# A change to a kernel

A Trainium2 kernel in Tile for eight cores. Each change is traced through the code before it is run; then its result is given, and at the end why.

## The inputs

From the reference program:

~~~python
D_MODEL = 1024
BATCH = 1
SEQ = 512
DEPTH = 2
MIX_WIDTH = D_MODEL
CONV_WIDTH = MIX_WIDTH // 2
ATT_WIDTH = MIX_WIDTH - CONV_WIDTH
HEAD_DIM = 64
N_ATT_HEADS = ATT_WIDTH // HEAD_DIM
N_CONV_GROUPS = CONV_WIDTH // HEAD_DIM
CONV_K = 3
N_MEM = 256
N_XHEADS = 4
XHEAD_DIM = D_MODEL // N_XHEADS
D_FF = 2816
Q_BLOCK = 128
EPS = 1e-6
IN_COLS = 3 * CONV_WIDTH + 3 * ATT_WIDTH + N_ATT_HEADS
SPLITS = [CONV_WIDTH, 2 * CONV_WIDTH, 3 * CONV_WIDTH,
          3 * CONV_WIDTH + ATT_WIDTH, 3 * CONV_WIDTH + 2 * ATT_WIDTH,
          3 * CONV_WIDTH + 3 * ATT_WIDTH]
kernel_name = "hybrid_conv_fox_macaron_memxattn"
_drawn_inputs = setup_float32
def setup_float32(seed: int = 0) -> dict:
    key = jax.random.key(0)
    ks = jax.random.split(key, 24)
    f32 = jnp.float32
    def w(k, shape, fan_in):
        return jax.random.normal(k, shape, f32) * (fan_in ** -0.5)
    def gain(k, shape):
        return 1.0 + 0.1 * jax.random.normal(k, shape, f32)
    return {
        "x": jax.random.normal(ks[0], (BATCH, SEQ, D_MODEL), f32),
        "mem": jax.random.normal(ks[1], (BATCH, N_MEM, D_MODEL), f32),
        "g_ffn1": gain(ks[2], (DEPTH, D_MODEL)),
        "w_ffn1_gu": w(ks[3], (DEPTH, D_MODEL, 2 * D_FF), D_MODEL),
        "w_ffn1_down": w(ks[4], (DEPTH, D_FF, D_MODEL), D_FF),
        "g_mix": gain(ks[5], (DEPTH, D_MODEL)),
        "w_mix_in": w(ks[6], (DEPTH, D_MODEL, IN_COLS), D_MODEL),
        "w_conv": w(ks[7], (DEPTH, CONV_K, CONV_WIDTH), CONV_K),
        "b_f": 2.0 + 0.5 * jax.random.normal(ks[8], (DEPTH, N_ATT_HEADS), f32),
        "g_conv_out": gain(ks[9], (DEPTH, CONV_WIDTH)),
        "g_att_out": gain(ks[10], (DEPTH, ATT_WIDTH)),
        "w_mix_out": w(ks[11], (DEPTH, MIX_WIDTH, D_MODEL), MIX_WIDTH),
        "g_xattn": gain(ks[12], (DEPTH, D_MODEL)),
        "g_mem": gain(ks[13], (DEPTH, D_MODEL)),
        "w_xq": w(ks[14], (DEPTH, D_MODEL, D_MODEL), D_MODEL),
        "w_xkv": w(ks[15], (DEPTH, D_MODEL, 2 * D_MODEL), D_MODEL),
        "w_xo": w(ks[16], (DEPTH, D_MODEL, D_MODEL), D_MODEL),
        "g_ffn2": gain(ks[17], (DEPTH, D_MODEL)),
        "w_ffn2_gu": w(ks[18], (DEPTH, D_MODEL, 2 * D_FF), D_MODEL),
        "w_ffn2_down": w(ks[19], (DEPTH, D_FF, D_MODEL), D_FF),
        "g_final": gain(ks[20], (D_MODEL,)),
    }
def setup_float32(seed=0):
    import zlib
    import numpy as np
    out = dict(_drawn_inputs(seed))
    spreads = {}
    factors = {'g_xattn': 5.229, 'g_mem': 3.328}
    for name, (base, spread) in spreads.items():
        noise = np.random.default_rng([zlib.crc32(name.encode()), seed]).standard_normal(out[name].shape)
        drawn = base * np.exp(spread * noise) if base else spread * noise
        out[name] = __import__('jax').numpy.asarray(drawn.astype(out[name].dtype))
    for name, factor in factors.items():
        out[name] = (out[name] * factor).astype(out[name].dtype)
    return out
def setup_inputs():
    return {k: jnp.asarray(v).astype(jnp.bfloat16) for k, v in setup_float32(0).items()}
~~~

## The kernel

This version passes the check below. Parts that the changes do not touch are left out, as marked.

~~~python
import concourse.bass as bass
import concourse.tile as tile
from concourse import mybir
ACT = mybir.ActivationFunctionType
ALU = mybir.AluOpType
AX = mybir.AxisListType
F32 = mybir.dt.float32
I32 = mybir.dt.int32
BF = mybir.dt.bfloat16
H16 = mybir.dt.float16
GROUP = [list(range(8))]
EPS = 1e-6
# ... lines 13 to 15 left out
def input_shard_spec():
    gain = (None, ALL8)
    return {
        "x": (None, None, ALL8),
        "mem": (None, None, ALL8),
        "g_ffn1": gain,
        "g_mem": gain,
# ... lines 23 to 32 left out
        "w_xq": (None, None, HEAD4),
        "w_xo": (None, None, ALL8),
    }
def kernel(tc, ins, outs):
    Kernel(tc, tc.nc, ins, outs[0]).build()
# ... lines 38 to 47 stand in the diff
            d.users.append((self, lat))
# ... lines 49 to 55 stand in the diff
        return t
    def issue(self):
        for t in reversed(self.tasks):
            t.tail = sum(d for _, d in t.steps) + max((lat + u.tail for u, lat in t.users), default=0.0)
        clock, todo = {}, list(self.tasks)
        waiting = {t.index: len(t.deps) for t in todo}
        ready = [t for t in todo if not t.deps]
        while ready:
            best = None
            for t in ready:
                if t.alloc and self.slots["att" if t.alloc == "acc" else t.alloc] < (3 if t.alloc == "acc" else 1):
                    continue
                at = max((d.end + lat for d, lat in t.deps), default=0.0)
                if t.steps:
                    at = max(at, clock.get(t.steps[0][0], 0.0))
                key = (round(at, 2), t.bulk, -t.tail - LEAD * (t.stream == 0))
                if best is None or key < best[0]:
                    best = key, t, at
# ... lines 74 to 79 stand in the diff
            if t.alloc:
                self.slots["att" if t.alloc == "acc" else t.alloc] -= 1
            if t.free:
                self.slots["att" if t.free == "acc" else t.free] += 1
            t.fn()
            ready.remove(t)
            for u, _ in t.users:
                waiting[u.index] -= 1
                if not waiting[u.index]:
                    ready.append(u)
class Kernel:
    def __init__(self, tc, nc, ins, out):
        self.tc, self.nc, self.ins, self.out = tc, nc, ins, out
    def build(self):
        tc, nc = self.tc, self.nc
        ET = mybir.EngineType
        with (
            tc.sbuf_pool(name="const", bufs=1) as self.cst,
            tc.sbuf_pool(name="wts", bufs=1) as self.wp,
            tc.sbuf_pool(name="xch", bufs=1) as self.xp,
# ... lines 100 to 107 stand in the diff
                tc.collective(replica_groups=GROUP, shared_outs=[t[:] for t in self.shared], sems=NSEM) as self.cc,
                tc.manual_schedule(engines={ET.PE, ET.Activation, ET.DVE, ET.Pool, ET.SP}),
            ):
                self.nsem = 0
                self.graph()
    def graph(self):
        self.plan = Plan({"mm": 3, "att": 5})
        self.task = self.plan.task
        self.loads_second()
        st = [self.start(s) for s in range(2)]
        for l in range(2):
            st = [self.ffn(s, l, 1, st[s], 4 + l) for s in range(2)]
# ... lines 120 to 128 stand in the diff
            self.finish(s, st[s])
        self.plan.issue()
    def mm(self):
        return self.pp.tile([128, 512], F32, name="mm", tag="mm", bufs=3)
    def acc(self):
        return self.pp.tile([128, 512], F32, name="acc", tag="att", bufs=5)
    def att(self):
        return self.pp.tile([128, 512], F32, name="att", tag="att", bufs=5)
    def buffers(self):
        self.shared = []
        def buf(shape, dtype, name):
            t = self.xp.tile(shape, dtype, name=name, tag=name, bufs=1)
            self.shared.append(t)
            return t
        self.xd = [buf([128, 8, 256], H16, f"xd{s}") for s in range(2)]
        self.hd = [buf([128, 22, 256], H16, f"hd{s}") for s in range(2)]
        self.yd = [[buf([128, 4, 256], H16, f"yd{s}{i}") for i in range(2)] for s in range(2)]
        self.od = [buf([128, 8, 2, 128], H16, f"od{s}") for s in range(2)]
        self.fd = [buf([128, 2, 8, 128], H16, f"fd{s}") for s in range(2)]
        self.md = [buf([128, 8, 256], H16, f"md{l}") for l in range(2)]
        self.ss = {(n, s): buf([128, 8, 2], F32, f"ss_{n}{s}") for n in "xca" for s in range(2)}
        self.ssm = buf([128, 8, 2], F32, "ss_m")
        w = self.wp
        self.gu = [w.tile([128, 2, 8, 352], BF, name=f"gu{b}") for b in range(2)]
        self.dn = [w.tile([128, 22, 128], BF, name=f"dn{b}") for b in range(2)]
        self.wi = w.tile([128, 8, 6, 64], BF, name="wi")
        self.wf = w.tile([128, 8, 1], BF, name="wf")
        self.wmo = w.tile([128, 2, 4, 128], BF, name="wmo")
        self.wq = w.tile([128, 8, 256], BF, name="wq")
        self.wxo = w.tile([128, 8, 128], BF, name="wxo")
        self.wkv = [w.tile([128, 2, 8, 256], BF, name=f"wkv{b}") for b in range(2)]
    def constants(self):
        nc, cst = self.nc, self.cst
        self.idf = cst.tile([128, 128], F32, name="idf")
# ... lines 163 to 177 left out
        self.one_h = cst.tile([128, 128], H16, name="one_h")
        nc.vector.memset(self.one_h[:], 1.0)
        self.g = cst.tile([128, 13], F32, name="g_f32")
        nc.vector.tensor_copy(self.g[:, 0:4], self.gbf[:, 0:4])
        maskf = cst.tile([128, 128], F32, name="maskf")
# ... lines 183 to 187 left out
        self.mask = cst.tile([128, 128], BF, name="mask")
        nc.gpsimd.tensor_copy(self.mask[:], maskf[:])
        self.upper = cst.tile([128, 128], F32, name="upper")
# ... lines 191 to 195 left out
        self.onesf = cst.tile([128, 128], F32, name="onesf")
        nc.gpsimd.memset(self.onesf[:], 1.0)
        self.qsc = cst.tile([128, 1], F32, name="qsc")
# ... lines 199 to 201 left out
        for l in range(2):
            t = cst.tile([128, 514], H16, name=f"ub{l}")
            nc.gpsimd.memset(t[:], 0.0)
            self.ub.append(t)
        self.sqy = {}
        for s in range(2):
            for n in ("c", "a"):
                t = self.cst.tile([128, 256], BF, name=f"sqy_{n}{s}")
                nc.gpsimd.memset(t[:], 0.0)
                self.sqy[n, s] = t
# ... lines 212 to 222 stand in the diff
        self.last_load, self.loads, self.W = None, [], {}
        self.load_ffn(0, 1, (), flight=9)
        self.ld_small = self.load_small()
# ... lines 226 to 233 stand in the diff
        self.wcb = cst.tile([64, 2, 3], BF, name="wc_bf")
        self.wc = cst.tile([64, 2, 3], F32, name="wc")
        self.gq = cst.tile([128, 13], F32, name="gq")
        self.taps = cst.tile([128, 2, 3, 128], BF, name="taps")
        nc.gpsimd.memset(self.taps[:], 0.0)
        self.bfb = cst.tile([128, 2], BF, name="bfr")
        self.bfr = cst.tile([128, 2], F32, name="bfr32")
        def fn():
            for i, n in enumerate(("g_mix", "g_xattn", "g_ffn2")):
                nc.sync.dma_start(out=g[:, 4 + 2 * i:6 + 2 * i], in_=ins[n].rearrange("l p -> p l"))
            nc.sync.dma_start(out=g[0:64, 10:12], in_=ins["g_conv_out"].rearrange("l p -> p l"))
            nc.sync.dma_start(out=g[64:128, 10:12], in_=ins["g_att_out"].rearrange("l p -> p l"))
            nc.sync.dma_start(out=g[:, 12:13], in_=ins["g_final"].rearrange("(p o) -> p o", o=1))
            for l in range(2):
                nc.sync.dma_start(out=self.wcb[:, l, :], in_=ins["w_conv"][l, :, :].rearrange("t p -> p t"))
                nc.sync.dma_start(out=self.bfb[:, l:l + 1], in_=ins["b_f"][l, bass.ds(self.pid, 1)].partition_broadcast(128))
        def conv():
            nc.vector.tensor_copy(self.g[:, 4:13], g[:, 4:13])
            nc.vector.tensor_scalar(self.gq[:], self.g[:], 0.25, None, op0=ALU.mult)
            nc.vector.tensor_copy(self.wc[:], self.wcb[:])
            nc.vector.tensor_copy(self.bfr[:], self.bfb[:])
        def taps():
            for l in range(2):
                for k in range(3):
                    nc.gpsimd.tensor_scalar(self.taps[0:64, l, k, 0:64], self.idb[0:64, 0:64], self.wc[:, l, k:k + 1], None, op0=ALU.mult)
# ... lines 259 to 265 stand in the diff
        box = []
        def fn():
            one = self.nc.sync.dma_start(out=out, in_=in_)
            box.append(one)
            if before is not None:
                self.tc.add_manual_dep(
                    one.ins, before[1][0].ins.name,
                    mybir.DependencyInfo(mybir.DependencyClass.Sync, mybir.DependencyReason.DATA), reason="pace",
                )
        t = self.task(fn, ("SP", 0.1), ("DMA", dma), deps=[*deps, self.last_load and (self.last_load, -9.0), before and before[0]], lat=1.9)
        self.loads.append((t, box))
        self.last_load = t
        return t
    def load_ffn(self, l, which, deps, flight=2):
        ins = self.ins
        gu_d, dn_d = ins[f"w_ffn{which}_gu"], ins[f"w_ffn{which}_down"]
        b = (2 * l + which - 1) % 2
        gu, dn = self.gu[b], self.dn[b]
        for i in range(2):
            for k2 in range(4):
                t = self.load(
                    gu[:, i, 2 * k2:2 * k2 + 2, :],
# ... lines 288 to 293 stand in the diff
            t = self.load(
                dn[:, 8 * j:8 * j + n, :].rearrange("p q c -> p (q c)"),
                rows[:, 128 * j:128 * j + w, :].rearrange("r (p q) c -> r p (q c)", p=16), 0.1 * n, deps, flight)
        self.W["dn", l, which] = dn, t
    def load_mix(self, l, deps):
        ins, pid = self.ins, self.pid
        w = ins["w_mix_in"]
        self.load(self.wf[:], w[l, :, bass.ds(pid + 3072, 1)].rearrange("(k p) c -> p k c", p=128), 0.45, deps)
        for slot, src in enumerate((1, 3, 2, 4, 0, 5)):
            t = self.load(self.wi[:, :, slot, :], w[l, :, bass.ds(pid * 64 + 512 * src, 64)].rearrange("(k p) c -> p k c", p=128), 0.73, deps)
        self.W["mix", l] = t
        for i in range(2):
            t = self.load(self.wmo[:, i, :, :], ins["w_mix_out"][l, 512 * i:512 * i + 512, :].rearrange("(p q) c -> p q c", q=4), 0.39, deps)
        self.W["mo", l] = t
    def load_x(self, l, deps):
        ins = self.ins
        for k in range(0, 8, 4):
            t = self.load(self.wq[:, k:k + 4, :], ins["w_xq"][l, 128 * k:128 * k + 512, :].rearrange("(k p) c -> p k c", p=128), 0.78, deps)
        self.W["xq", l] = t
        for k in range(0, 8, 4):
            t = self.load(self.wxo[:, k:k + 4, :], ins["w_xo"][l, 128 * k:128 * k + 512, :].rearrange("(k p) c -> p k c", p=128), 0.73, deps)
        self.W["xo", l] = t
    def load_kv(self, l, deps):
        ins = self.ins
        head = self.nc.s_assert_within((self.pid >> 1) * 256, 0, 768)
        for i in range(2):
            for k in range(0, 8, 2):
                t = self.load(
                    self.wkv[l][:, i, k:k + 2, :],
                    ins["w_xkv"][l, 128 * k:128 * k + 256, bass.ds(head + 1024 * i, 256)].rearrange("(k p) c -> p k c", p=128), 0.39, deps)
        self.W["kv", l] = t
    def memory_in(self, after):
        nc, task = self.nc, self.task
        st = self.mem = {}
        def tr():
            st["ps"] = ps = self.pp.tile([128, 256], BF, name="tp", tag="att", bufs=5)
            for i in range(2):
                nc.tensor.transpose(ps[:, 128 * i:128 * i + 128], self.mo[:, i, :], self.idb[:])
        def sq():
            st["sq"] = q = self.sb.tile([128, 256], BF, name="sq", tag="sqm", bufs=1)
            nc.scalar.activation(q[:], st["ps"][:], ACT.Square)
        def msg(l):
            st[l] = m = self.sb.tile([128, 256], H16, name="msg", tag="msgm", bufs=2)
            nc.vector.tensor_scalar(m[:], st["ps"][:], self.g[:, 2 + l:3 + l], None, op0=ALU.mult)
        t = task(tr, ("PE", 0.2), alloc="att")
        a = task(sq, ("ACT", 0.31), deps=[t])
        ms = [task(lambda l=l: msg(l), ("DVE", 0.34), deps=[t]) for l in range(2)]
        done = task(lambda: None, deps=[a, *ms], free="att", lat=0.0)
        arr = self.send_sumsq(lambda: st["sq"], self.mean, self.ssm, [done], after)
# ... lines 343 to 349 stand in the diff
        def kmm(d, k0):
            if k0 == 0:
                kv["ps", d] = self.mm()
            for k in range(k0, k0 + 4):
                nc.tensor.matmul(kv["ps", d][:, 0:256], wkv[:, 0, k, 128 * d:128 * d + 128], md[:, k, :], start=k == 0, stop=k == 7)
        def kev(d):
            if d == 0:
                kv["K"] = self.xp.tile([128, 2, 256], H16, name="K", tag="K", bufs=2)
            nc.vector.tensor_mul(kv["K"][:, d, :], kv["ps", d][:, 0:256], st["rowsm"][:])
        def vmm(m, k0):
            if k0 == 0:
                kv["ps", 2 + m] = self.mm()
            for k in range(k0, k0 + 4):
                nc.tensor.matmul(kv["ps", 2 + m][:, 0:256], md[:, k, 128 * m:128 * m + 128], wkv[:, 1, k, :], start=k == 0, stop=k == 7)
        def vev(m):
            if m == 0:
                kv["V"] = self.xp.tile([128, 2, 256], H16, name="V", tag="V", bufs=2)
            nc.scalar.activation(kv["V"][:, m, :], kv["ps", 2 + m][:, 0:256], ACT.Copy, scale=st["rm"][:, m:m + 1])
# ... lines 368 to 374 stand in the diff
    def send(self, args, dma, deps, repeat="R p f -> S p R f", **kw):
        def fn():
            dst, src = args()
            sem = self.cc.sems[self.nsem]
# ... lines 379 to 385 stand in the diff
            st["ps"] = ps = self.att()
            q = sq()
            for i in range(2):
                nc.tensor.matmul(ps[:, i:i + 1], q[:, 128 * i:128 * i + 128], lhs[:], start=True, stop=True)
        def ev():
            st["sm"] = sm = self.sb.tile([128, 2], F32, name="ssm", tag="ssm", bufs=6)
            nc.vector.tensor_scalar(sm[:], st["ps"][:, 0:2], EPS / 8, None, op0=ALU.add)
        t = self.task(mm, ("PE", 0.06), deps=deps, alloc="att")
        t = self.task(ev, ("DVE", 0.07), deps=[t], free="att")
        return self.send(lambda: (ss[:], st["sm"][:]), 0.02, [t, *after], "R p t -> S p R t")
    def rstd_rows(self, ss, st, key, deps, want_rows=True, want_r=True):
        nc, task = self.nc, self.task
# ... lines 398 to 407 left out
        def mm():
            st["psr" + key] = ps = self.att()
            for i in range(2):
                nc.tensor.matmul(ps[:, 128 * i:128 * i + 128], st["h" + key][:, i:i + 1].to_broadcast([128, 128]), self.idh[:], start=True, stop=True)
        def ev():
            st["rows" + key] = rows = self.sb.tile([128, 256], F32, name="rows" + key, tag="rows" + key, bufs=2 if key in "ac" else 1)
            nc.scalar.copy(rows[:], st["psr" + key][:, 0:256])
        t = task(red, ("DVE", 0.09), deps=deps)
        r = task(pw, ("POOL", 0.66), deps=[t])
        if not want_rows:
            return r, None
        t = task(half, ("DVE", 0.07), deps=[r]) if want_r else r
        t = task(mm, ("PE", 0.13), deps=[t], alloc="att")
        return r, task(ev, ("ACT", 0.26), deps=[t], free="att", lat=0.2)
    def scaled_x(self, s, st, key, gcol, t):
# ... lines 423 to 429 stand in the diff
        def sq():
            st["sq"] = q = self.sb.tile([128, 256], BF, name="sq", tag=f"sq{s}", bufs=2)
            nc.scalar.activation(q[:], st["x"][:], ACT.Square)
        xd = self.xd[s]
        a = self.send(lambda: (xd[:], st["msg"][:]), 1.46, [m])
# ... lines 435 to 441 left out
        return self.sb.tile([128, 256], F32, name="xr", tag=f"xr{s}", bufs=2)
    def start(self, s):
        STREAM[0] = s
        nc, task, st = self.nc, self.task, {}
        def tr():
            st["ps"] = ps = self.pp.tile([128, 256], BF, name="tp", tag="att", bufs=5)
            for i in range(2):
                nc.tensor.transpose(ps[:, 128 * i:128 * i + 128], self.xo[:, 2 * s + i, :], self.idb[:])
        def ev():
            st["x"] = self.new_x(s)
            nc.vector.tensor_copy(st["x"][:], st["ps"][:])
        def msg():
            nc.scalar.activation(self.new_msg(s, st)[:], st["ps"][:], ACT.Copy, scale=self.g[:, 0:1])
        t = task(tr, ("PE", 0.2), alloc="att")
        m = task(msg, ("ACT", 0.31), deps=[t])
        t = task(ev, ("DVE", 0.34), deps=[t])
        task(lambda: None, deps=[m, t], free="att", lat=0.0)
        if s:
            m = task(lambda: None, deps=[m, (self.W["gu", 0, 1][1], -1.0)], lat=0.0)
        return (st, *self.send_x(s, st, m, t))
    def ffn(self, s, l, which, state, gcol):
        STREAM[0] = s
        nc, task = self.nc, self.task
        st, arrived, summed = state
        gu, lgu = self.W["gu", l, which]
        dn, ldn = self.W["dn", l, which]
        xd, hd = self.xd[s], self.hd[s]
        _, rows = self.rstd_rows(self.ss["x", s], st, f"x{s}", [summed], want_r=False)
        def up(j, w, h, k0):
            if k0 == 0:
                st["ps", j, h] = self.mm()
            ps = st["ps", j, h]
            for k in range(k0, k0 + 4):
                nc.tensor.matmul(ps[:w, 0:256], gu[:, h, k, 128 * j:128 * j + w], xd[:, k, :], start=k == 0, stop=k == 7)
        def gate(j, w):
            st["z", j] = z = self.sb.tile([128, 256], F32, name="gz", tag="gz", bufs=3)
            nc.vector.tensor_mul(z[:w], st["ps", j, 0][:w, 0:256], st[f"rowsx{s}"][:w])
        def tanh(j, w):
            st["th", j] = th = self.sb.tile([128, 256], F32, name="th", tag="th", bufs=3)
            nc.scalar.activation(th[:w], st["z", j][:w], ACT.Tanh, scale=0.5)
        def gated(j, w):
            st["zu", j] = zu = self.sb.tile([128, 256], F32, name="zu", tag="zu", bufs=3)
            nc.vector.tensor_mul(zu[:w], st["z", j][:w], st["ps", j, 1][:w, 0:256])
        def hidden(j, w):
            st["hid", j] = hid = self.sb.tile([128, 256], H16, name="hid", tag="hid", bufs=4)
            nc.vector.scalar_tensor_tensor(hid[:w], st["th", j][:w], 1.0, st["zu", j][:w], op0=ALU.add, op1=ALU.mult)
# ... lines 488 to 492 left out
        def scaled():
            st["dx"] = dx = self.sb.tile([128, 256], F32, name="dx", tag="dx", bufs=2)
            nc.vector.tensor_mul(dx[:], st["acc"][:, 0:256], st[f"rowsx{s}"][:])
        def residual():
# ... lines 497 to 512 stand in the diff
                "R (p q) f -> S (R p) q f", sizes={"p": 16}))
        t, self.hid_sent = None, arr[-1]
        for j in range(3):
            for i in range(8 * j, min(8 * j + 8, 22), 4):
                q = min(4, 22 - i)
                t = task(lambda i=i, q=q: down(i, q), ("PE", 0.131 * q), deps=[arr[j], ldn, t and (t, 0.0)], alloc="acc" if i == 0 else None, bulk=1)
        self.gu_done = [*self.gu_done, ups[-1]] if s else [ups[-1]]
        self.dn_done = [*self.dn_done, t] if s else [t]
        def message():
            nc.vector.scalar_tensor_tensor(self.new_msg(s, st)[:], st["dx"][:], g025, st["xg"][:], op0=ALU.mult, op1=ALU.add)
        t = sc = task(scaled, ("DVE", 0.34), deps=[t], free="acc")
        msg = None
        if gcol is not None:
            g025 = self.gq[:, gcol:gcol + 1]
            xg = self.scaled_x(s, st, "x", self.g[:, gcol:gcol + 1], st["xt"])
            msg = task(message, ("DVE", 0.4), deps=[t, xg])
        t = task(residual, ("DVE", 0.34), deps=[t, xg if gcol is not None else None])
        if s == 1:
            if (l, which) == (0, 1):
                self.load_ffn(1, 1, self.gu_done + self.dn_done)
            elif (l, which) == (0, 2):
                self.load_ffn(1, 2, self.gu_done + self.dn_done)
        if gcol is None:
            return st, sc, t
        return (st, *self.send_x(s, st, msg, t))
    def mix(self, l, states):
        nc = self.nc
        m = {}
        def shared():
            m["cn"] = self.sb.tile([128, 4], F32, name="cn", tag="cn", bufs=2)
            m["ka"] = self.sb.tile([128, 512], H16, name="ka", tag="ka", bufs=2)
            m["vt"] = self.sb.tile([128, 4, 128], H16, name="vt", tag="vt", bufs=2)
# ... lines 545 to 556 stand in the diff
        nc, task = self.nc, self.task
        st, arrived, summed = state
        wi, wf, wo = self.wi, self.wf, self.wmo
        lw, lo = self.W["mix", l], self.W["mo", l]
        xd, t0, ub = self.xd[s], 256 * s, self.ub[l]
        r, rows = self.rstd_rows(self.ss["x", s], st, f"x{s}", [summed])
        rk = f"rowsx{s}"
        def gates():
            st["psf"] = psf = self.att()
            for i in range(2):
                for k in range(8):
                    nc.tensor.matmul(psf[:, i:i + 1], xd[:, k, 128 * i:128 * i + 128], wf[:, k, :], start=k == 0, stop=k == 7)
        def small(n):
            return self.sb.tile([128, 2], F32, name=n, tag=f"{n}{s}", bufs=2)
        def g1():
            st["z"] = z = small("z")
            for i in range(2):
                nc.vector.tensor_scalar(z[:, i:i + 1], st["psf"][:, i:i + 1], st[f"rx{s}"][:, i:i + 1], self.bfr[:, l:l + 1], op0=ALU.mult, op1=ALU.add)
            st["az"] = az = small("az")
            nc.vector.scalar_tensor_tensor(az[:], z[:], -1.0, z[:], op0=ALU.mult, op1=ALU.max)
        def g2():
            st["t"] = t = small("t")
            nc.scalar.activation(t[:], st["az"][:], ACT.Exp, scale=-1.0)
        def g3():
            t, y = st["t"], small("ly")
            nc.vector.tensor_scalar(y[:], t[:], LN[3], LN[2], op0=ALU.mult, op1=ALU.add)
            nc.vector.tensor_mul(y[:], y[:], t[:])
            nc.vector.scalar_tensor_tensor(y[:], y[:], LN[1], t[:], op0=ALU.add, op1=ALU.mult)
            nc.vector.scalar_tensor_tensor(y[:], y[:], LN[0], t[:], op0=ALU.add, op1=ALU.mult)
            st["y"] = y
        def g4():
            st["ex"] = ex = small("lex")
            nc.scalar.activation(ex[:], st["y"][:], ACT.Exp, scale=-1.0)
        def g5():
            ex, t, z, y = st["ex"], st["t"], st["z"], st["y"]
            nc.vector.scalar_tensor_tensor(ex[:], t[:], 1.0, ex[:], op0=ALU.add, op1=ALU.mult)
            lf, pre = m["lf"], m["pre"]
            nc.vector.scalar_tensor_tensor(lf[:, 2 * s:2 * s + 2], ex[:], -1.0, st["zy"][:], op0=ALU.mult, op1=ALU.add)
# ... lines 595 to 602 left out
        def cum():
# ... lines 604 to 606 left out
                nc.tensor.matmul(psc[:, 0:2], self.upper[:], lf[:, 0:2], start=True, stop=False)
                nc.tensor.matmul(psc[:, 1:2], self.onesf[:], lf[:, 0:1], start=False, stop=True)
            else:
                nc.tensor.matmul(psc[:, 0:2], self.upper[:], lf[:, 2:4], start=True, stop=False)
                nc.tensor.matmul(psc[:, 0:2], self.onesf[:], m["pre"][:], start=False, stop=True)
# ... lines 612 to 624 stand in the diff
                st["ps1", h] = self.mm()
            for k in range(k0, k0 + 4):
                nc.tensor.matmul(st["ps1", h][:, 0:256], wi[:, k, 2 * h:2 * h + 2, :], xd[:, k, :], start=k == 0, stop=k == 7)
        def proj3(k0):
            if k0 == 0:
                st["ps3"] = self.mm()
            for k in range(k0, k0 + 4):
                nc.tensor.matmul(st["ps3"][:, 0:256], wi[:, k, 4:6, :], xd[:, k, :], start=k == 0, stop=k == 7)
        def rq_():
            st["rq"] = rq = self.sb.tile([128, 256], F32, name="rq", tag="rq", bufs=2)
            nc.scalar.activation(rq[:], st[rk][:], ACT.Copy, scale=self.qsc[:])
# ... lines 636 to 651 left out
        rq = task(rq_, ("ACT", 0.4), deps=[rows])
        p = task(lambda: proj1(0, 0), ("PE", 0.55), deps=[(f, 0.0)], alloc="mm")
        p = task(lambda: proj1(0, 4), ("PE", 0.55), deps=[(p, 0.0)])
        q = task(q_, ("DVE", 0.34), deps=[p, rq], free="mm")
        p = task(lambda: proj1(1, 0), ("PE", 0.55), deps=[(p, 0.0)], alloc="mm")
        p = task(lambda: proj1(1, 4), ("PE", 0.55), deps=[(p, 0.0)])
        k = task(k_, ("DVE", 0.34), deps=[p, rows, first], free="mm")
# ... lines 659 to 676 left out
        c = task(conv, ("PE", 0.4), deps=[u, self.ld_taps], alloc="att")
        c = task(conv_gate, ("DVE", 0.34), deps=[c, b], free="att")
# ... lines 679 to 696 left out
        def vexp(i):
            n = 128 * (2 * s + i + 1)
            st["e", i] = e = self.sb.tile([128, 512], H16, name="e", tag="e", bufs=3)
            st["sm", i] = sm = self.sb.tile([128, 1], F32, name="sm", tag="sm", bufs=4)
            nc.scalar.activation(e[:, 0:n], st["pss", i][:, 0:n], ACT.Exp, bias=st["nmx", i][:], accum_out=sm[:])
# ... lines 702 to 706 left out
                nc.tensor.matmul(st["pso"][:, 128 * i:128 * i + 128], m["vt"][:, j, :], st["pT", i][:, 128 * j:128 * j + 128], start=j == 0, stop=j == t)
        outs = []
        for i in range(2):
            n = 2 * s + i + 1
# ... lines 711 to 717 stand in the diff
            st["yma"] = ym = self.sb.tile([128, 256], H16, name="yma", tag="yma", bufs=2)
            nc.vector.tensor_scalar(ym[64:128, :], st["pso"][64:128, 0:256], self.g[64:128, 10 + l:11 + l], None, op0=ALU.mult)
        def att_sq():
            nc.scalar.activation(self.sqy["a", s][64:128, :], st["pso"][64:128, 0:256], ACT.Square)
        a1 = task(att_out, ("DVE", 0.4), deps=outs)
        a2 = task(att_sq, ("ACT", 0.31), deps=outs)
        task(lambda: None, deps=[a1, a2], free="acc", lat=0.0)
        ya = self.send(lambda: (self.yd[s][1][:], st["yma"][64:128, :]), 0.73, [a1], "R (p q) f -> S (R p) q f", sizes={"p": 16})
        ssa = self.send_sumsq(lambda: self.sqy["a", s], self.half, self.ss["a", s], [a2])
        _, rc = self.rstd_rows(self.ss["c", s], st, "c", [ssc], want_r=False)
        _, ra = self.rstd_rows(self.ss["a", s], st, "a", [ssa], want_r=False)
        def omm(i):
            st["psm", i] = self.mm()
# ... lines 731 to 736 left out
        def scaled():
# ... lines 738 to 744 left out
        def message():
            nc.vector.scalar_tensor_tensor(self.new_msg(s, st)[:], st["t2"][:], gcol, st["xg"][:], op0=ALU.mult, op1=ALU.add)
        o1 = task(lambda: omm(0), ("PE", 0.7), deps=[yc, lo], alloc="mm")
        o2 = task(lambda: omm(1), ("PE", 0.7), deps=[(o1, 0.0), ya], alloc="mm")
        t1 = task(part, ("DVE", 0.8), deps=[o1, rc], free="mm")
        xg = self.scaled_x(s, st, "t1", gcol, t1)
        t = task(scaled, ("DVE", 0.34), deps=[o2, ra, t1], free="mm")
# ... lines 752 to 755 left out
    def probs_T(self, st, i, blocks, t):
        nc, task = self.nc, self.task
# ... lines 758 to 762 left out
        def mm():
            st["psp", i] = psp = self.att()
            for j in range(blocks):
                nc.tensor.matmul(psp[:, 128 * j:128 * j + 128], st["e", i][:, 128 * j:128 * j + 128], st["dg", i][:], start=True, stop=True)
# ... lines 767 to 780 left out
    def xattn(self, s, l, state):
        STREAM[0] = s
        nc, task = self.nc, self.task
        st, arrived, summed = state
        wq, wo = self.wq, self.wxo
        kv, kvt = self.KV[l]
        xd, od = self.xd[s], self.od[s]
        par = (self.pid & 1) * 128
        r, _ = self.rstd_rows(self.ss["x", s], st, f"x{s}", [summed], want_rows=False)
# ... lines 790 to 808 left out
        def vexp():
            st["e", 0] = e = self.sb.tile([128, 512], H16, name="e", tag="e", bufs=3)
            st["sm", 0] = sm = self.sb.tile([128, 1], F32, name="sm", tag="sm", bufs=4)
            nc.scalar.activation(e[:, 0:256], st["pss", 0][:, 0:256], ACT.Exp, bias=st["nmx", 0][:], scale=st["ro"][:], accum_out=sm[:])
# ... lines 813 to 834 left out
        t = task(score, ("PE", 0.26), deps=[t, kvt], alloc="att")
        t = task(vmax, ("DVE", 0.55), deps=[t, ro])
        t = task(vexp, ("ACT", 0.36), deps=[t], free="att", lat=0.25)
        t = self.probs_T(st, 0, 2, t)
        t = task(pv, ("PE", 0.26), deps=[t], alloc="att")
        t = task(oev, ("ACT", 0.26), deps=[t], free="att")
        t = self.send(lambda: (od[:], st["om"][:]), 1.46, [t], "R p d t -> S p R d t")
        t = ot = task(omm, ("PE", 1.05), deps=[t, self.W["xo", l]], alloc="acc")
# ... lines 843 to 846 left out
        def message():
            nc.vector.scalar_tensor_tensor(self.new_msg(s, st)[:], st["acc"][:, 0:256], gcol, st["xg"][:], op0=ALU.mult, op1=ALU.add)
        xg = self.scaled_x(s, st, "x", gcol, st["xt"])
        msg = task(message, ("DVE", 0.34), deps=[t, xg])
        t = task(residual, ("DVE", 0.34), deps=[t, (msg, 0.0)], free="acc")
        return (st, *self.send_x(s, st, msg, t))
    def finish(self, s, state):
        STREAM[0] = s
        nc, task = self.nc, self.task
        st, dx, t = state
        xg = self.scaled_x(s, st, "x", self.g[:, 12:13], st["xt"])
        def scaled():
            st["y"] = y = self.sb.tile([128, 256], H16, name="y", tag="y", bufs=2)
            nc.vector.scalar_tensor_tensor(y[:], st["dx"][:], self.gq[:, 12:13], st["xg"][:], op0=ALU.mult, op1=ALU.add)
        def sq():
            st["sq"] = q = self.sb.tile([128, 256], BF, name="sq", tag=f"sq{s}", bufs=2)
            nc.scalar.activation(q[:], st["x"][:], ACT.Square)
        def tr():
            st["ps"] = ps = self.pp.tile([128, 2, 128], H16, name="tp", tag="att", bufs=5)
            for i in range(2):
                nc.tensor.transpose(ps[:, i, :], st["y"][:, 128 * i:128 * i + 128], self.idh[:])
# ... lines 868 to 874 stand in the diff
        fd = self.fd[s]
        b = self.send_sumsq(lambda: st["sq"], self.mean, self.ss["x", s], [b])
        a = self.send(lambda: (fd[:], st["ym"][:]), 1.46, [a], "R p t f -> S p t R f")
        r, _ = self.rstd_rows(self.ss["x", s], st, f"x{s}", [b], want_rows=False)
        def out(i):
# ... lines 880 to 892 stand in the diff
~~~

## The check

Each version is built for the chip and then run in the instruction-level simulator with its race detector on. The run must end, and the outputs must be finite and agree with the reference within bounds. A version can fail by a data race, a semaphore race, a deadlock, NaN or inf, wrong values, a read of memory that it has not written, or a refusal by the build. The simulator fills memory that was never written with NaN and refuses most reads of bytes that still belong to an earlier tile. Tile gives a tile its slot at its first write; tiles of one tag take their slots in the order in which the code first writes them, while other ready work may be reordered; a deadlock over slots is found when the kernel is built. The race detector takes semaphore waits and drains, with what follows from them, as order. Queue order serves between TensorE's matmuls and transposes, except in the row-tile case below; on another engine it does not order a compute instruction's write after an earlier compute instruction's read, whatever the distance. It also counts as data races, when nothing orders them, two engines on one PSUM bank and 32-partition quadrant, reads included; two matmuls from different row tiles of one tiling mode into one bank and quadrant; and two Pool instructions in which different Q7 cores both read or both write the same 16 partitions, the cores being counted from each operand's start partition. A wait on an engine's compute instruction covers its earlier compute instructions. Most reads of SBUF or PSUM bytes last written under another tensor's name are refused, padding included.

## Change 1, to the kernel above

~~~diff
--- before.py
+++ after.py
@@ -38,10 +38,12 @@
 STREAM = [0]
 LN = (0.997449, -0.471301, 0.225686, -0.058757)
 LEAD = 10
+LAT = {"PE": 0.2, "DVE": 0.14, "ACT": 0.17}
 class Task:
     def __init__(self, fn, steps, deps, alloc, free, lat, index):
         self.fn, self.steps, self.alloc, self.free, self.lat, self.index = fn, steps, alloc, free, lat, index
-        deps = [d if isinstance(d, tuple) else (d, d.lat) for d in deps if d is not None]
+        own = steps[0][0] if steps else None
+        deps = [d if isinstance(d, tuple) else (d, 0.02 if d.steps and own == d.steps[-1][0] != "DMA" else d.lat) for d in deps if d is not None]
         self.deps = deps
         self.users, self.tail, self.end = [], 0.0, None
         for d, lat in deps:
@@ -49,7 +51,9 @@
 class Plan:
     def __init__(self, slots):
         self.slots, self.tasks = dict(slots), []
-    def task(self, fn, *steps, deps=(), alloc=None, free=None, lat=0.13, bulk=0):
+    def task(self, fn, *steps, deps=(), alloc=None, free=None, lat=None, bulk=0):
+        if lat is None:
+            lat = LAT.get(steps[-1][0], 0.14) if steps else 0.0
         t = Task(fn, steps, deps, alloc, free, lat, len(self.tasks))
         t.stream, t.bulk = STREAM[0], bulk
         self.tasks.append(t)
@@ -74,6 +78,9 @@
             assert best is not None, "no task can run"
             _, t, at = best
             for engine, d in t.steps:
+                if engine is None:
+                    at += d
+                    continue
                 at = max(at, clock.get(engine, 0.0)) + d
                 clock[engine] = at
             t.end = at
@@ -100,8 +107,8 @@
             tc.sbuf_pool(name="work", bufs=2) as self.sb,
             tc.psum_pool(name="ps", bufs=1) as self.pp,
         ):
+            self.buffers()
             self.pid = nc.partition_id()
-            self.buffers()
             self.loads_first()
             self.constants()
             with (
@@ -120,9 +127,10 @@
             if l == 0:
                 self.memory_in([(self.hid_sent, -1.0)])
             if l == 0:
-                self.kv(0)
-                self.kv(1)
+                self.kv(0, None)
             st = self.mix(l, st)
+            if l:
+                self.kv(1, self.mix_first)
             st = [self.xattn(s, l, st[s]) for s in range(2)]
             st = [self.ffn(s, l, 2, st[s], 1 if l == 0 else None) for s in range(2)]
         for s in range(2):
@@ -212,11 +220,11 @@
     def loads_first(self):
         nc, ins, cst = self.nc, self.ins, self.cst
         self.xo = self.sb.tile([128, 4, 128], BF, name="xo", tag="xo", bufs=1)
+        self.gbf = g = cst.tile([128, 13], BF, name="g_bf")
+        gains = lambda i, n: nc.scalar.dma_start(out=g[:, 2 * i:2 * i + 2], in_=ins[n].rearrange("l p -> p l"))
         for s in range(2):
-            nc.sync.dma_start(out=self.xo[:, 2 * s:2 * s + 2, :], in_=ins["x"][0, 256 * s:256 * s + 256, :].rearrange("(i p) c -> p i c", p=128))
-        self.gbf = g = cst.tile([128, 13], BF, name="g_bf")
-        for i, n in enumerate(("g_ffn1", "g_mem")):
-            nc.scalar.dma_start(out=g[:, 2 * i:2 * i + 2], in_=ins[n].rearrange("l p -> p l"))
+            nc.scalar.dma_start(out=self.xo[:, 2 * s:2 * s + 2, :], in_=ins["x"][0, 256 * s:256 * s + 256, :].rearrange("(i p) c -> p i c", p=128))
+            gains(s, ("g_ffn1", "g_mem")[s])
         self.mo = self.sb.tile([128, 2, 128], BF, name="mo", tag="mo", bufs=1)
         nc.scalar.dma_start(out=self.mo[:], in_=ins["mem"][0, :, :].rearrange("(i p) c -> p i c", p=128))
     def loads_second(self):
@@ -226,8 +234,8 @@
         self.load_mix(0, ())
         self.load_kv(0, ())
         self.load_x(0, ())
+        self.load_ffn(0, 2, ())
         self.load_kv(1, ())
-        self.load_ffn(0, 2, ())
     def load_small(self):
         nc, ins, cst = self.nc, self.ins, self.cst
         g = self.gbf
@@ -259,7 +267,7 @@
         t = self.task(fn, ("SP", 5.0), deps=[(self.last_load, -9.0)], lat=2.5)
         self.last_load = t
         t = self.task(conv, ("DVE", 0.4), deps=[t])
-        self.ld_taps = self.task(taps, ("POOL", 1.2), deps=[t])
+        self.ld_taps = self.task(taps, ("POOL", 2.5), deps=[t])
         return t
     def load(self, out, in_, dma, deps=(), flight=2):
         before = self.loads[-flight] if len(self.loads) >= flight else None
@@ -288,6 +296,8 @@
                     gu_d[l, 256 * k2:256 * k2 + 256, bass.ds(self.pid * 352 + 2816 * i, 352)].rearrange("(k p) c -> p k c", p=128),
                     0.54, deps, flight)
         self.W["gu", l, which] = gu, t
+        if (l, which) == (0, 1):
+            self.W["first"] = [t for t, _ in self.loads]
         rows = dn_d[l, :, :].rearrange("(r x) c -> r x c", r=8)
         for j in range(3):
             w, n = (128, 8) if j < 2 else (96, 6)
@@ -343,7 +353,7 @@
         self.md_in = [self.send(lambda l=l: (self.md[l][:], st[l][:]), 1.46, [ms[l], arr]) for l in range(2)]
         self.mem_r, self.mem_rows = self.rstd_rows(self.ssm, st, "m", [arr])
         self.KV = {}
-    def kv(self, l):
+    def kv(self, l, after):
         nc, task, st = self.nc, self.task, self.mem
         wkv, md = self.wkv[l], self.md[l]
         kv = {}
@@ -368,7 +378,7 @@
         ev, b = [], None
         for fn, fe, eng, r in ((kmm, kev, "DVE", self.mem_rows), (vmm, vev, "ACT", self.mem_r)):
             for d in range(2):
-                a = task(lambda fn=fn, d=d: fn(d, 0), ("PE", 0.525), deps=[self.md_in[l], self.W["kv", l], r, b and (b, 0.0)], alloc="mm", bulk=1)
+                a = task(lambda fn=fn, d=d: fn(d, 0), ("PE", 0.525), deps=[self.md_in[l], self.W["kv", l], r, after, b and (b, 0.0)], alloc="mm", bulk=1)
                 b = task(lambda fn=fn, d=d: fn(d, 4), ("PE", 0.525), deps=[(a, 0.0)], bulk=1)
                 ev.append(task(lambda fe=fe, d=d: fe(d), (eng, 0.34), deps=[b, *ev[-1:]], free="mm"))
         self.KV[l] = kv, task(lambda: None, deps=ev, lat=0.0)
@@ -379,7 +389,7 @@
             self.nsem += 1
             inc = self.cc.remote_dma_broadcast_einops(dst, src, remote_sem=sem, repeat=repeat, **kw)
             self.cc.wait_inc(sem, inc, acquire=[dst])
-        return self.task(fn, ("POOL", 0.06), ("DMA", dma), deps=deps, lat=1.45)
+        return self.task(fn, ("POOL", 0.03), (None, 0.37), ("DMA", dma), deps=deps, lat=0.35)
     def send_sumsq(self, sq, lhs, ss, deps, after=()):
         nc, st = self.nc, {}
         def mm():
@@ -423,7 +433,7 @@
         def fn():
             st["xg"] = m = self.sb.tile([128, 256], F32, name="xg", tag=f"xg{s}", bufs=1)
             self.nc.scalar.activation(m[:], st[key][:], ACT.Copy, scale=gcol)
-        return self.task(fn, ("ACT", 0.31), deps=[t, self.ld_small])
+        return self.task(fn, ("ACT", 0.4), deps=[t, self.ld_small])
     def send_x(self, s, st, m, t):
         nc, task = self.nc, self.task
         st["xt"] = t
@@ -497,16 +507,32 @@
             xr = self.new_x(s)
             nc.vector.scalar_tensor_tensor(xr[:], st["dx"][:], 0.25, st["x"][:], op0=ALU.mult, op1=ALU.add)
             st["x"] = xr
-        ups, arr = [], []
+        ups, arr, done = [], [], {}
+        early = (s, l, which) == (0, 0, 1)
+        if early:
+            def first_up(j, w, h, k2):
+                if k2 == 0:
+                    st["ps", j, h] = self.att() if h else self.mm()
+                for k in (2 * k2, 2 * k2 + 1):
+                    nc.tensor.matmul(st["ps", j, h][:w, 0:256], gu[:, h, k, 128 * j:128 * j + w], xd[:, k, :], start=k == 0, stop=k == 7)
+            t = None
+            for h in range(2):
+                for k2 in range(4):
+                    for j in range(3):
+                        t = done[j, h] = task(
+                            lambda j=j, h=h, k2=k2: first_up(j, 128 if j < 2 else 96, h, k2), ("PE", 0.3),
+                            deps=[arrived, self.W["first"][4 * h + k2], t], alloc=None if k2 else ("att" if h else "mm"))
+            ups = [t]
         for j in range(3):
             w, q = (128, 8) if j < 2 else (96, 6)
-            for h in range(2):
+            for h in range(2) if not early else ():
                 for k0 in (0, 4):
                     t = task(lambda j=j, w=w, h=h, k0=k0: up(j, w, h, k0), ("PE", 0.525), deps=[arrived, lgu, *((u, 0.0) for u in ups[-1:])], alloc=None if k0 else "mm", bulk=1)
                     ups.append(t)
-            t = task(lambda j=j, w=w: gate(j, w), ("DVE", 0.34), deps=[ups[-3], rows], free="mm")
+                done[j, h] = t
+            t = task(lambda j=j, w=w: gate(j, w), ("DVE", 0.34), deps=[done[j, 0], rows], free="mm")
             th = task(lambda j=j, w=w: tanh(j, w), ("ACT", 0.31), deps=[t])
-            t = task(lambda j=j, w=w: gated(j, w), ("DVE", 0.34), deps=[t, ups[-1]], free="mm")
+            t = task(lambda j=j, w=w: gated(j, w), ("DVE", 0.34), deps=[t, done[j, 1]], free="att" if early else "mm")
             t = task(lambda j=j, w=w: hidden(j, w), ("DVE", 0.34), deps=[t, th])
             arr.append(self.send(
                 lambda j=j, w=w, q=q: (hd[:, 8 * j:8 * j + q, :], st["hid", j][:w]), 0.182 * q, [t],
@@ -545,12 +571,13 @@
             m["lf"] = self.sb.tile([128, 4], F32, name="lf", tag="lf", bufs=2)
             m["pre"] = self.sb.tile([128, 2], F32, name="pre", tag="pre", bufs=2)
         first = self.task(shared)
-        out, self.mix_done, before = [], [], {}
+        out, self.mix_done, before, self.gates = [], [], {}, []
         for s in range(2):
             state, before = self.mix_stream(s, l, states[s], m, before, first)
             out.append(state)
         if l == 0:
             self.load_mix(1, self.mix_done)
+        self.mix_first = self.gates[0]
         return out
     def mix_stream(self, s, l, state, m, other, first):
         STREAM[0] = s
@@ -612,13 +639,14 @@
         def neg():
             nc.vector.tensor_scalar(m["cn"][:, 2 * s:2 * s + 2], st["psc"][:, 0:2], -1.0, None, op0=ALU.mult)
         f = task(gates, ("PE", 0.45), deps=[arrived, lw], alloc="att")
-        c = task(g1, ("DVE", 0.45), deps=[f, r, self.ld_small], free="att")
+        self.gates.append(f)
+        c = task(g1, ("DVE", 0.57), deps=[f, r, self.ld_small], free="att")
         c = task(g2, ("ACT", 0.1), deps=[c], lat=0.2)
         c = task(g3, ("DVE", 0.67), deps=[c])
         e = task(g4, ("ACT", 0.1), deps=[c], lat=0.2)
         c = task(g6, ("DVE", 0.27), deps=[c])
         c = lft = task(g5, ("DVE", 0.47), deps=[c, e, first, other.get("lf")])
-        c = task(cum, ("PE", 0.3), deps=[c], alloc="att", lat=0.2)
+        c = task(cum, ("PE", 0.39), deps=[c], alloc="att")
         cn = task(neg, ("DVE", 0.1), deps=[c, first], free="att")
         def proj1(h, k0):
             if k0 == 0:
@@ -711,7 +739,7 @@
             t = task(lambda i=i: score(i), ("PE", 0.08 * n + 0.3 + s), deps=[q, k, other.get("k"), other.get("c")], alloc="att")
             t = task(lambda i=i: decay(i, 2 * s, 2 * s + i + 1), ("PE", 0.25 * i + 0.25), deps=[(t, 0.0), cn])
             t = task(lambda i=i: vmax(i), ("DVE", 0.07 + 0.13 * n), deps=[t])
-            t = task(lambda i=i: vexp(i), ("ACT", 0.26 + 0.1 * n), deps=[t], free="att", lat=0.15)
+            t = task(lambda i=i: vexp(i), ("ACT", 0.35 + 0.08 * n), deps=[t], free="att")
             t = self.probs_T(st, i, n, t)
             outs.append(task(lambda i=i: pv(i), ("PE", 0.06 * n), deps=[t, v, *outs, other.get("v")], alloc="acc" if i == 0 else None))
         def att_out():
@@ -868,7 +896,7 @@
         def ev():
             st["ym"] = ym = self.sb.tile([128, 2, 128], H16, name="yo", tag="yo", bufs=2)
             nc.scalar.copy(ym[:], st["ps"][:])
-        a = task(scaled, ("DVE", 0.4), deps=[dx, xg])
+        a = task(scaled, ("DVE", 0.4), deps=[dx, xg, t])
         b = task(sq, ("ACT", 0.31), deps=[t])
         a = task(tr, ("PE", 0.22), deps=[a], alloc="att")
         a = task(ev, ("ACT", 0.26), deps=[a], free="att")
@@ -880,13 +908,10 @@
             if "o" not in st:
                 st["o"] = self.sb.tile([128, 2, 8, 128], BF, name="o", tag="o", bufs=1)
             o, rr = st["o"], st[f"rx{s}"]
-            if i:
-                nc.scalar.activation(o[:, i, :, :], fd[:, i, :, :], ACT.Copy, scale=rr[:, i:i + 1])
-            else:
-                nc.vector.tensor_scalar(o[:, i, :, :], fd[:, i, :, :], rr[:, i:i + 1], None, op0=ALU.mult)
+            nc.vector.tensor_scalar(o[:, i, :, :], fd[:, i, :, :], rr[:, i:i + 1], None, op0=ALU.mult)
         def store(i):
             nc.sync.dma_start(out=self.out[0, 256 * s + 128 * i:256 * s + 128 * i + 128, :], in_=st["o"][:, i, :, :].rearrange("p r f -> p (r f)"))
         for i in range(2):
-            t = task(lambda i=i: out(i), (("DVE", "ACT")[i], 0.7), deps=[a, r])
+            t = task(lambda i=i: out(i), ("DVE", 0.4), deps=[a, r])
             task(lambda i=i: store(i), ("SP", 0.6), deps=[t])
 NSEM = 2 * (2 + 2 * 17 + 4) + 3
~~~

### Trace

1. Hunks in order.
- `LAT`, `Task.__init__`, `Plan.task`: latency estimates only. No buffer.
- `issue`: a step whose engine is `None` adds time without a clock entry.
- `build`: `self.buffers()` moves before `nc.partition_id()`.
- `graph`: `kv(1)` moves to layer 1, after `mix`, behind `self.mix_first`. Touches tags `K`, `V`, `mm`, `md[1]`, `wkv[1]`, `rowsm`, `rm`.
- `loads_first`: the `xo` DMAs move from the sync to the scalar queue, interleaved with the `g_bf` loads.
- `loads_second`: `load_ffn(0, 2)` precedes `load_kv(1)`.
- `ld_taps`, `send`, `scaled_x`, `g1`, `cum`, `vexp`: cost numbers only; `send` gains `(None, 0.37)`.
- `load_ffn`: `W["first"]` records the first loads.
- `kv`: extra dependency `after`.
- `ffn`: `first_up` for (s, l, which) = (0, 0, 1); three `mm` and three `att` PSUM tiles; `done` replaces `ups[-3]`, `ups[-1]`.
- `mix`: `self.gates`, `self.mix_first`.
- `finish`: `scaled` also depends on `t`; both `out(i)` run on VectorE into tag `o`.

2. Planner arithmetic. In `own == d.steps[-1][0] != "DMA"` the guard `d.steps and` covers tasks without steps. `t.steps[0][0]` of a send is still "POOL", and its last step is "DMA", so `None` never keys `clock`. These numbers change only the order of `t.fn()`; a task is still emitted after all its `deps`. Data order then comes from Tile's tracking of each tile's accesses.

3. `buffers()` only declares tiles and does not read `self.pid`. `pid` is set before `loads_first`. Nothing breaks.

4. `loads_first`. s=0 loads `xo[:, 0:2]` and `g[:, 0:2]` from `g_ffn1`; s=1 loads `xo[:, 2:4]` and `g[:, 2:4]` from `g_mem`. These are the old columns. BF to BF, no cast, and the Trainium skill, "DMA: Bandwidth & Descriptors", states that a DMA issued from ACT is HWDGE like one from SP. `constants` reads `gbf[:, 0:4]` afterwards.

5. `W["first"]`. `load_ffn(0, 1, (), flight=9)` is the first call after `self.loads = []`. The loop i=0..1, k2=0..3 gives eight entries, index 4i+k2, writing `gu[:, i, 2*k2:2*k2+2, :]`. `first_up` waits on `first[4*h+k2]` and reads `gu[:, h, k]` for k = 2k2, 2k2+1. h=0,k2=0: entry 0, k=0,1. h=1,k2=3: entry 7, k=6,7. The indices match.

6. `first_up` accumulation. Order: h, then k2, then j. h=0,k2=0 opens `mm` tiles for j=0,1,2 with `start=k == 0`; k2=3 closes them with k=7. Three groups are open at once. Can one `start` clear another group's bits? The Trainium skill, "PSUM — Partial Sum Buffer", says a first matmul clears the bits of its own 2 KiB bank only. Each tile is `[128, 512]` F32, 2048 bytes per partition, a whole bank of its own. j=2 reads columns 256:352 of 352 and writes `[:96, 0:256]`, which `gate` and `gated` read as `[:w]`. Closed.

7. `done[j, h]` is overwritten at each k2 and ends as the k2=3 task. `gate` waits on `done[j, 0]`, `gated` on `done[j, 1]`. In the ordinary path `done[j, 0]` is the second of four tasks, the old `ups[-3]`, and `done[j, 1]` is the old `ups[-1]`. In the early path `ups = [t]` is the last task, h=1,k2=3,j=2, and the chain through `t` puts the other 23 before it, so `gu_done` still covers every read of `gu[0]`. Allocs: three `mm`, three `att`; frees: three `mm` in `gate`, three `att` in `gated`. Balanced.

8. Can the early path starve the planner? It holds all 3 `mm` slots until `gate`, which needs `rows` for stream 0. `rows` needs one `att` for `send_sumsq` and one for the broadcast `mm`. If h=1 takes 3 of the 5 `att` first, 2 remain. Other holders at that time are `start`'s `tr`, `memory_in`'s `tr`, sum-of-squares and row tiles, all freed by tasks that allocate nothing. An `acc` needs a count of at least 3; stream 1's `down` needs its own `mm` tiles first. If stream 1 takes the `mm` slots first, its `gate` and `gated` free them needing only `att` for `rows`. Its h=0 tile is freed by `gate`, so it never waits on an `mm` it cannot get. No cycle on either order, and the `assert best is not None` holds.

9. PSUM readers. `gate` and `gated` are both VectorE, each with one PSUM input, after the last matmul into that tile. No second engine reads those tiles.

10. Load swap. `load_ffn(0, 2)` has b = 1 and writes `gu[1]`, `dn[1]`, untouched before. `load_kv(1)` writes `wkv[1]`, read only by `kv(1)`. Neither has a reuse dependency. The pacing edge names `self.loads[-2]`, an earlier load emitted first through `before[0]`.

11. `kv(1, self.mix_first)`. At l=1 `mix` resets `self.gates`, so `gates[0]` is stream 0's layer-1 gates task, and `KV[1]` exists before `xattn` reads `self.KV[l]`. Do its inputs survive? `md[1]` has its own buffer and one send. `rowsm` has `bufs=1` under a tag made once, for key "m". The allocation of `rm` is in lines left out. Previously `K` and `V` for both layers lived together in `bufs=2`; now the overlap is no greater.

12. The message behind `md[1]`. Its send still depends on `ms[l]` and `arr`, with `msgm` at `bufs=2` for two tiles. The arrival wait `wait_inc(sem, inc, acquire=[dst])` is emitted in the send, which `kv` depends on. The send count is unchanged, so `NSEM` stands. A broadcast from core A can land on core B only into `md[1]`, which has no earlier reader.

13. `mm` pressure in layer 1. Each `kv` tile is freed by `kev` or `vev`, which depend only on `b` and the previous evacuation. Mix's `omm(0)`, `omm(1)`: `part` frees the first without a further `mm` slot. `kv(1)` depends on nothing in mix beyond `gates`, so it always drains.

14. Shared buffers under a new order. `xd`, `hd`, `od`, `ss` are rewritten by peers. Protection comes from the dependency chain: a peer's next send to `xd[s]` follows its `down`, which needs every core's `hd` message, which follows that core's reads of `xd[s]`. In the early path the j=0 message follows `gated(0)`, after `done[0, 1]`, while j=1,2 at k2=3 may still read `xd`. The residual needs the whole `down` chain including `arr[2]`, which follows `done[2, 1]`, the last reader. Closed by `deps=[arr[j], ldn, ...]`. Moving `kv(1)` removes no link of these chains.

15. `finish`. `scaled` reads `dx` and `xg`; `xg` takes `st["x"]` at emission, with dependency `st["xt"]` and none on `residual`, which rebinds `st["x"]`. If `xg` were emitted after `residual`, it would scale the new x and double-count `dx`. With `gcol` None, `residual` depends only on `sc`. `xg` is ready once `xt` ends, a whole feed-forward earlier, and the planner picks the smallest `at`; ACT's clock cannot stay ahead for that whole span, so `xg` is emitted first. The added `t` only delays `scaled`.

16. `out(i)` for i=1 now is the instruction i=0 already used: H16 SBUF in, F32 pointer scalar, BF out. The halves `o[:, 0]`, `o[:, 1]` are disjoint. Tag `o` has `bufs=1`; the second stream's tile waits for the first's release after its stores. If both streams' `out` interleave on VectorE (s0 i0, s1 i0, s0 i1), the in-order queue under `manual_schedule` would block, since s1 i0 waits on a release needing s0 i1. Both `out` tasks of a stream share `deps=[a, r]`; after i=0 VectorE's clock rises, and a ready stream-1 task ties on `at`. `LEAD` favours stream 0 in the tie. If stream 1 starts first the tie goes against it, but stream 0 leads throughout, so that order is unlikely.

17. Weighing. No certain fault appears. The riskiest new access is the interleaved accumulation with six PSUM tiles held, closed by the bank-sized tiles of `mm()` and `att()` and the two spare `att` slots. A slot deadlock on `o` or another small tag under the new order remains possible but is not shown. The forecast is a pass.

Verdict before the run: it passes the check (chance of passing: 80 in 100).

### Result

The version deadlocked.

~~~text
concourse.bass_interp.DeadlockException: Deadlock detected!
Tile gz_401 (needed by I-402, InstTensorTensor from kernel.py::488) is waiting for a slot of tag 'gz' (without tag= or offset=, a tile's tag is its name) of pool 'work' (bufs=3); all of that tag's slots are held by gz_362, gz_369, gz_385.
Tile mm_446 (needed by I-447, InstMatmult from kernel.py::485) is waiting for a slot of tag 'mm' (without tag= or offset=, a tile's tag is its name) of pool 'ps' (bufs=3); all of that tag's slots are held by mm_364, mm_403, mm_425.
If the tiles on a line above must be live at the same time, raise bufs= for their tag or give some of them another tag.
Core 0, ins I-415, InstActivation from kernel.py::491 deadlocked waiting for instruction I-402, InstTensorTensor from kernel.py::488 to complete in instruction I-415
Core 0, ins I-424, InstTensorTensor from kernel.py::494 deadlocked waiting for instruction I-402, InstTensorTensor from kernel.py::488 to complete in instruction I-424
Core 0, ins I-431, InstTensorScalarPtr from kernel.py::497 deadlocked waiting for instruction I-415, InstActivation from kernel.py::491 to complete in instruction I-431
Core 0, ins I-431, InstTensorScalarPtr from kernel.py::497 deadlocked waiting for instruction I-424, InstTensorTensor from kernel.py::494 to complete in instruction I-431
Core 0, ins I-435, InstRemoteDMABroadcastHostgenTriggerAnt from kernel.py::390 deadlocked waiting for instruction I-431, InstTensorScalarPtr from kernel.py::497 to complete in instruction I-435
Core 0, ins I-436, InstRemoteWaitInc from kernel.py::391 deadlocked waiting for instruction I-435, InstRemoteDMABroadcastHostgenTriggerAnt from kernel.py::390 to complete in instruction I-436
Core 0, ins I-445, InstTensorTensor from kernel.py::488 deadlocked waiting for instruction I-402, InstTensorTensor from kernel.py::488 to start in instruction I-445
[cut]
~~~

## Trying a fix

I-402 at line 488 is `gate`, blocked because gz_362, gz_369 and gz_385 hold all three `gz` slots; I-415, I-424 and I-431 are its `tanh`, `gated` and `hidden`. The message is cut before further waiters. `first_up` finishes h=0 for every j before h=1, so stream 0 can emit three gates before any `gated`. Its chain dependency `t` costs 0.02, so stream 1's `up` wins at an equal PE clock and interleaves. Stream 1's gate then precedes, in the VectorE queue, stream 0's `gated`, which alone frees `gz`. mm_364, mm_403 and mm_425 only stay held behind that. A repair by order alone must order stream 1's ups after `first_up`, and can put its gates behind stream 0's `hidden`, because `th` has three slots too. Larger `gz` alone would move the cycle to `th`. `finish` has a similar exposure: both `out` halves share VectorE and one `o` slot.

~~~diff
--- before.py
+++ after.py
@@ -121,4 +121,5 @@
         self.plan = Plan({"mm": 3, "att": 5})
         self.task = self.plan.task
+        self.last_out = None
         self.loads_second()
         st = [self.start(s) for s in range(2)]
@@ -524,4 +525,8 @@
                             deps=[arrived, self.W["first"][4 * h + k2], t], alloc=None if k2 else ("att" if h else "mm"))
             ups = [t]
+        ahead = [None] * 3
+        if (s, l, which) == (1, 0, 1):
+            ups, ahead = [self.gu_done[0]], self.hid_tasks
+        self.hid_tasks = []
         for j in range(3):
             w, q = (128, 8) if j < 2 else (96, 6)
@@ -531,8 +536,9 @@
                     ups.append(t)
                 done[j, h] = t
-            t = task(lambda j=j, w=w: gate(j, w), ("DVE", 0.34), deps=[done[j, 0], rows], free="mm")
+            t = task(lambda j=j, w=w: gate(j, w), ("DVE", 0.34), deps=[done[j, 0], rows, ahead[j]], free="mm")
             th = task(lambda j=j, w=w: tanh(j, w), ("ACT", 0.31), deps=[t])
             t = task(lambda j=j, w=w: gated(j, w), ("DVE", 0.34), deps=[t, done[j, 1]], free="att" if early else "mm")
             t = task(lambda j=j, w=w: hidden(j, w), ("DVE", 0.34), deps=[t, th])
+            self.hid_tasks.append(t)
             arr.append(self.send(
                 lambda j=j, w=w, q=q: (hd[:, 8 * j:8 * j + q, :], st["hid", j][:w]), 0.182 * q, [t],
@@ -913,5 +919,5 @@
             nc.sync.dma_start(out=self.out[0, 256 * s + 128 * i:256 * s + 128 * i + 128, :], in_=st["o"][:, i, :, :].rearrange("p r f -> p (r f)"))
         for i in range(2):
-            t = task(lambda i=i: out(i), ("DVE", 0.4), deps=[a, r])
+            t = self.last_out = task(lambda i=i: out(i), ("DVE", 0.4), deps=[a, r, self.last_out])
             task(lambda i=i: store(i), ("SP", 0.6), deps=[t])
 NSEM = 2 * (2 + 2 * 17 + 4) + 3
~~~

Stream 1's gate j now follows stream 0's `hidden` j, so the oldest `gz`, `th` and `zu` tiles have their last uses queued first. Stream 1's ups start only after stream 0 holds all its PSUM tiles, so the planner cannot starve it. No tile grows. Both `out` tasks of stream 0 precede stream 1's. What remains is a second slot deadlock or a race elsewhere in the changed order, hidden by this early stop; a pass is somewhat more likely. Chance of passing: 70 in 100.

The patched version passed the check.

The run confirms that the patched order closes the slot cycle; it was not on a chip. The `ahead` edges order the reported cycle away, so "must order stream 1's ups after `first_up`" is too strong for that cycle. The `up` edge guards another case: an `mm` slot taken by stream 1 before `first_up` holds its three, with stream 1's `gate` then waiting on stream 0's `hidden`. Neither kind of edge, nor the `out` edge, was tested alone. "`gated`, which alone frees `gz`" is false: `tanh` reads `z` too. "after stream 0 holds all its PSUM tiles" is false: `down` takes its `acc` tile later. That larger `gz` moves the cycle was not run.

## Why change 1 failed

A slot returns only after its tile's last reader. `Plan({"mm": 3, "att": 5})` counts PSUM slots only, so emission order alone must keep the live `z` tiles within `bufs=3`: enough readers have to be emitted on VectorE before the next `gate`. Before the change, `gate` and `gated` of one j shared one `up` chain, one j after another, which likely kept them close.

On a chip. The build stops while the instructions are being ordered, so no program exists and nothing reaches a chip.

The trace in hindsight. Step 8 asked the slot question for PSUM only and closed with "No cycle on either order". Its claim that stream 1's `gate` and `gated` free their banks "needing only `att` for `rows`" is false, since `gate` also needs a slot of `gz`. Step 7 wrote down that `gate` waits on `done[j, 0]` and `gated` on `done[j, 1]` without following the gap, and step 1 omitted `gz` and `th`.

The printed `tag="gz", bufs=3`, the read of `st["z", j]` in `gated`, `free="mm"` on `gate`, and the loops of `first_up`, with `h` outside `j`, were enough to see the danger. Step 16 made the in-order argument, but for `o` alone; the patched version orders those tasks. Step 2 is right that the numbers change only the order, but no later step took that order up for `gz`. Step 17 mentioned "another small tag" without counting one.

To carry over. When a change under a manual schedule widens the gap between a tile's writer and its last reader on the same engine, count how many tiles of that tag, across all streams, can have their first write queued ahead of the first tile's last reader. If the count exceeds `bufs` and none of the earlier tiles can have had its last reader by then, the write that lacks a slot blocks the reader that would free one. The same holds where the reader is on another engine but waits on something queued behind that write. Count above all for tags that the kernel's own planner does not track.
